# A change to a kernel

A Trainium2 kernel in raw Bass for eight cores. Each change is traced through the code before it is run; then its result is given, and at the end why.

## The inputs

From the reference program:

~~~python
D_MODEL = 1024
BATCH = 8
SEQ = 2048
DEPTH = 2
N_MIXERS = 2
GMLP_CHUNK = 128
GMLP_WIDTH = 2 * D_MODEL
GMLP_GROUPS = 8
GMLP_GROUP_DIM = GMLP_WIDTH // GMLP_GROUPS
N_HEADS = 8
HEAD_DIM = D_MODEL // N_HEADS
MOBA_BLOCK = 256
MOBA_TOPK = 3
MOBA_QCHUNK = 16
ROPE_THETA = 10000.0
D_FF = 2816
CONV_WIDTH = 3
EPS = 1e-6
NEG_INF = -1e30
N_A_LAYERS = (DEPTH + 1) // 2
N_B_LAYERS = DEPTH // 2
def setup_inputs(seed: int = 0) -> dict:
    key = jax.random.key(seed)
    ks = jax.random.split(key, 16)
    f32 = jnp.float32
    nrm = lambda k, shape, s: jax.random.normal(k, shape, f32) * s
    return {
        "x": nrm(ks[0], (BATCH, SEQ, D_MODEL), 1.0),
        "mix_norm": 1.0 + nrm(ks[1], (DEPTH, D_MODEL), 0.05),
        "a_w_in": nrm(ks[2], (N_A_LAYERS, D_MODEL, 2 * GMLP_WIDTH), D_MODEL ** -0.5),
        "a_v_gain": 1.0 + nrm(ks[3], (N_A_LAYERS, GMLP_WIDTH), 0.05),
        "a_w_s": nrm(ks[4], (N_A_LAYERS, GMLP_GROUPS, GMLP_CHUNK, GMLP_CHUNK), GMLP_CHUNK ** -0.5),
        "a_b_s": 1.0 + nrm(ks[5], (N_A_LAYERS, GMLP_GROUPS, GMLP_CHUNK), 0.1),
        "a_w_out": nrm(ks[6], (N_A_LAYERS, GMLP_WIDTH, D_MODEL), GMLP_WIDTH ** -0.5),
        "b_w_qkv": nrm(ks[7], (N_B_LAYERS, D_MODEL, 3 * D_MODEL), D_MODEL ** -0.5),
        "b_w_o": nrm(ks[8], (N_B_LAYERS, D_MODEL, D_MODEL), D_MODEL ** -0.5),
        "ffn_norm": 1.0 + nrm(ks[9], (DEPTH, D_MODEL), 0.05),
        "ffn_w_up": nrm(ks[10], (DEPTH, D_MODEL, 2 * D_FF), D_MODEL ** -0.5),
        "ffn_conv_w": nrm(ks[11], (DEPTH, CONV_WIDTH, 2 * D_FF), CONV_WIDTH ** -0.5),
        "ffn_conv_b": nrm(ks[12], (DEPTH, 2 * D_FF), 0.02),
        "ffn_w_down": nrm(ks[13], (DEPTH, D_FF, D_MODEL), D_FF ** -0.5),
        "final_norm": 1.0 + nrm(ks[14], (D_MODEL,), 0.05),
    }
~~~

## The kernel

This version passes the check below. Parts that the changes do not touch are left out, as marked.

~~~python
import numpy as np
import concourse.bass as bass
import concourse.mybir as mybir
from concourse.bass_utils import run_bass_kernel_spmd
F32 = mybir.dt.float32
BF16 = mybir.dt.bfloat16
I32 = mybir.dt.int32
AF = mybir.ActivationFunctionType
ALU = mybir.AluOpType
AX = mybir.AxisListType
D = 1024
SEQ = 2048
NB = 8
DFF = 2816
EPS = 1e-6
ROPE_THETA = 10000.0
BIG = 3.0e38
SLOTS = 4
C_GAIN = 0
C_VG = 40
C_CW = 56
C_CB = C_CW + 264
C_WS = C_CB + 88
C_BB = C_WS + 1024
NCONST = C_BB + 1024
def slab_defs():
# ... lines 27 to 32 left out
    for dc in range(8):
# ... lines 34 to 40 left out
    for h in range(8):
        d[f"Wqk{h}"] = 8 * 2 * 128
        d[f"Wvh{h}"] = 8 * 128
    for hg in range(2):
        for dh in range(2):
            d[f"Wob{hg}_{dh}"] = 4 * 4 * 128
    return d
def slab_offsets():
    offs = {}
    o = 0
    for k, n in slab_defs().items():
        offs[k] = (o, n)
        o += n
    return offs, o
class Signal:
    def __init__(self, nc, name, steps, by=1):
        self.sem = nc.alloc_semaphore(name)
        self.at = {step: by * (n + 1) for n, step in enumerate(steps)}
        self.last = by * len(self.at)
NORMS = (0, 2, 1, 3, 4)
HALVES = range(2)
TILES = range(4)
CHUNKS = range(8)
HEADS = range(8)
STEPS = [(t, n) for t in TILES for n in range(2 * t + 2)]
NS = len(STEPS)
UNITS = [("k", 0), ("k", 1), ("k", 2), ("k", 3), ("q", 2), ("q", 3), ("q", 0), ("q", 1), ("v", 0), ("v", 1), ("v", 2), ("v", 3)]
AHEAD = 2
def first_col(t, n):
    return 256 if n == 2 * t + 1 else 0
def masked_cols(t, n):
    if t < 2 or n > 2 * t:
        return None
    return (256, 512) if n == 2 * t else (0, 512)
def chunks_in(h, i):
    if h == 7:
        return []
    first = i + sum(STEPS[k][1] == 0 for k in range(i))
    return [first, first + 1] if STEPS[i][1] == 0 else [first]
OUT_IN_LAST = {4: (0, 0, 2), 5: (0, 2, 4), 6: (0, 4, 6), 7: (0, 6, 7), 8: (0, 7, 8),
               9: (1, 0, 2), 10: (1, 2, 4), 11: (1, 4, 5), 12: (1, 5, 6), 13: (1, 6, 7), 14: (1, 7, 8),
               15: (2, 0, 2), 16: (2, 2, 4), 17: (2, 4, 6), 18: (2, 6, 7), 19: (2, 7, 8)}
def extras_in(h, i):
    x = []
    if i == 0 and h == 0:
        x.append(("flip", 0))
    if i == (1 if h == 7 else 0) and h not in (0, 4):
        x.append(("out", h - 1, 3))
    if i == 3:
        x.append(("out", h, 0))
    if i == 8:
        x.append(("out", h, 1))
    if i == (13 if h == 7 else 15):
        x.append(("out", h, 2))
    if h < 7 and i == 13:
        x.append(("gate", h + 1))
    if h < 7 and i == 17:
        x.append(("flip", h + 1))
    if h == 7 and i in OUT_IN_LAST:
        tt, a, b = OUT_IN_LAST[i]
        x += [("wo", 1, tt, dc) for dc in range(a, b)]
    return x
def extras_behind(h):
    if h % 4 != 3:
        return []
    early = [("wo", 0, tt, dc) for tt in range(3) for dc in range(8)] if h == 3 else []
    return early + [("out", h, 3)] + [("wo", h // 4, 3, dc) for dc in range(8)]
def bank_users():
    order = [("unit", 0, u) for u in range(12)] + [("gate", 0)]
    for h in range(8):
        for i in range(NS):
            order += [("unit", h + 1, c // 2) for c in chunks_in(h, i) if c % 2 == 0]
            order += extras_in(h, i)
        order += extras_behind(h)
    bank, before, last = {}, {}, {}
    b = 1
    for user in order:
        b = user[2] % 2 if user[0] == "unit" else 1 - b
        bank[user], before[user], last[b] = b, last.get(b), user
    return bank, before
BANK, BEFORE = bank_users()
def bank_done_before(h, i):
    t, n = STEPS[i]
    if n == 2 * t + 1:
        return h, t, 0
    if n == 0 and t > 0:
        return h, t - 1, 1
    if n == 0 and h > 0:
        return h - 1, 3, 1
    return None
def step_ahead(h, i, by):
    g = h * NS + i + by
    return (g // NS, g % NS) if g < 8 * NS else None
def slab_order():
    seq = []
# ... lines 136 to 139 left out
    def ffn(l):
        for G in range(2):
            yield from (("Wup%d_%d" % (l, G * 11 + j), 0) for j in range(11))
            yield from (("Wd%d_%d_%d" % (l, G, dc), 0) for dc in CHUNKS)
    seq += ffn(0)
    for h in HEADS:
        seq += [("Wqk%d" % h, 0), ("Wvh%d" % h, 0)]
        if h == 4:
# ... lines 148 to 151 left out
def build_nc():
    nc = bass.Bass("TRN2", target_bir_lowering=False)
    offs, WTOT = slab_offsets()
    xT_d = nc.dram_tensor("xT", [8, 128, SEQ], F32, kind="ExternalInput").ap()
    consts_d = nc.dram_tensor("consts", [128, NCONST], F32, kind="ExternalInput").ap()
    wts_d = nc.dram_tensor("wts", [128, WTOT], F32, kind="ExternalInput").ap()
    out_d = nc.dram_tensor("outT", [8, 128, SEQ], F32, kind="ExternalOutput").ap()
    tab_d = nc.dram_tensor("ropetab", [2, 128, SEQ], F32, kind="Internal").ap()
    mask_d = nc.dram_tensor("maskrows", [8, 8, 1024], BF16, kind="Internal").ap()
    SB_LIMIT = 227328
    sb_off = [16512]
    def alloc(name, shape, dt, at=None):
        n = 2 if dt == BF16 else 4
        for s_ in shape[1:]:
            n *= s_
        off = sb_off[0] if at is None else at
        off = (off + 63) // 64 * 64
        assert off + n <= SB_LIMIT, (name, off, n)
        t = nc.alloc_sbuf_tensor_at(name, list(shape), dt, offset=off)
        if at is None:
            sb_off[0] = off + n
        return t
# ... lines 174 to 177 left out
    ident = alloc("ident", [128, 128], BF16)
# ... lines 179 to 183 left out
    ARENA = sb_off[0]
# ... lines 185 to 205 left out
    R = 3
# ... lines 207 to 212 left out
    attnT = alloc("attnT", [128, 4, SEQ], BF16)
# ... lines 214 to 237 left out
    an = alloc("an", [128, 2, 2, 2, 128], BF16, at=late + 4096)
    cm = alloc("cm", [128, 2, 256], BF16, at=wsb_at)
    pair = [nc.alloc_psum_tensor("pair%d" % i, [128, 2, 512], F32) for i in range(2)]
    single = [nc.alloc_psum_tensor("pb%d" % i, [128, 512], F32) for i in range(4, 8)]
# ... lines 242 to 244 left out
    O_STEP = 132
    def sig(name, steps, by=1):
        return Signal(nc, name, steps, by)
    SLABS = slab_order()
    SLAB_AT = {key: i for i, key in enumerate(SLABS)}
    w_landed = [sig("w_landed%d" % s, [i for i in range(len(SLABS)) if i % SLOTS == s], 16) for s in range(SLOTS)]
    def slab(name, turn=0):
        i = SLAB_AT[(name, turn)]
        return wslots[i % SLOTS], w_landed[i % SLOTS].sem, w_landed[i % SLOTS].at[i]
# ... lines 254 to 259 left out
    iota_done = sig("iota_done", ["io_f", "pcol", "tpos", "cm", "blk"])
    setup = sig("setup", ["ident", "ones", "eps", "msk", "wsb", "half", "freq0", "sign"]
                + ["%s%d" % (w, i) for w in ("sin", "cos") for i in range(6)] + ["signed", "cm", "elig", "negb", "ones_v0", "ones_v1"])
    table = sig("table", ["freq", "sin", "cos"])
    sq_act = sig("sq_act", [(g, c) for g in NORMS for c in (0, 2, 4, 6)])
    sq_dve = sig("sq_dve", [(g, c) for g in NORMS for c in (1, 3, 5, 7)])
    stat_mm = sig("stat_mm", [(g, c, tt) for g in NORMS for c in CHUNKS for tt in TILES])
    rs_ln = sig("rs_ln", [(g, tt) for g in NORMS for tt in TILES])
    rs_ok = sig("rs_ok", [(g, tt) for g in NORMS for tt in TILES])
    y_ok = sig("y_ok", [(g, tt, c) for g in NORMS[:-1] for tt in TILES for c in CHUNKS])
    fin_ok = sig("fin_ok", [(c, tt) for c in CHUNKS for tt in TILES])
    VB = [(half, vb, ch) for half in HALVES for vb in range(4) for ch in CHUNKS]
    UT = [(half, fc, tt) for half in HALVES for fc in range(16) for tt in range(2)]
    WO = [(half, dc, tt) for half in HALVES for dc in CHUNKS for tt in range(2)]
# ... lines 274 to 278 left out
    LG = [(l, G) for l in range(2) for G in range(2)]
    UP = [(l, G, n) for l, G in LG for n in range(44)]
    DN = [(l, G, dc, tt) for l, G in LG for dc in CHUNKS for tt in TILES]
# ... lines 282 to 287 left out
    HU = [(h, u) for h in HEADS for u in range(12)]
    RU = [(h, u) for h in HEADS for u in range(8)]
    ST = [(h, i) for h in HEADS for i in range(NS)]
    OB = [(h, t, x) for h in HEADS for t in TILES for x in range(2)]
    OT = [(h, t) for h in HEADS for t in TILES]
    WB = [(hg, tt, dc) for hg in range(2) for tt in TILES for dc in CHUNKS]
    unit_mm = sig("unit_mm", HU)
    r1_ok, rope_ok = sig("r1_ok", RU), sig("rope_ok", RU)
    r2_ok = sig("r2_ok", RU, 2)
    vh_ok = sig("vh_ok", [(h, u) for h in HEADS for u in range(8, 12)])
    km_sum, km_ok, gate_mm, flip_mm, mrow_ok = (sig(n, HEADS) for n in ("km_sum", "km_ok", "gate_mm", "flip_mm", "mrow_ok"))
    gate = sig("gate", [(h, w) for h in HEADS for w in ("gm", "cmp", "rank", "sel", "nm")])
    mask_out = sig("mask_out", HEADS, 16)
    mask_in2, mask_in3 = sig("mask_in2", HEADS, 32), sig("mask_in3", HEADS, 32)
    score_mm, p_exp, pv_mm = sig("score_mm", ST), sig("p_exp", ST), sig("pv_mm", ST)
    p_own = sig("p_own", [(h, i) for h, i in ST if STEPS[i][1] >= 2 * STEPS[i][0]])
    p_sel = sig("p_sel", [(h, i) for h, i in ST if masked_cols(*STEPS[i])])
    rec_ok, an_ok = sig("rec_ok", OB), sig("an_ok", OB)
    turn_mm, at_ok = sig("turn_mm", OT), sig("at_ok", OT)
    wb_mm, wb_add = sig("wb_mm", WB), sig("wb_add", WB)
    slab_done = {}
    for half in HALVES:
        for vb in range(4):
            for kh in range(2):
                slab_done["Wv%d_%d" % (vb, kh), half] = (v_mm, (half, vb, 7))
        for fc in range(16):
            slab_done["Wu%d" % fc, half] = (u_mm, (half, fc, 1))
        for dc in CHUNKS:
            slab_done["Wo%d" % dc, half] = (wo_mm, (half, dc, 1))
    for l, G in LG:
        for j in range(11):
            slab_done["Wup%d_%d" % (l, G * 11 + j), 0] = (up_mm, (l, G, 4 * j + 3, "u"))
        for dc in CHUNKS:
            slab_done["Wd%d_%d_%d" % (l, G, dc), 0] = (dn_mm, (l, G, dc, 3))
    for h in HEADS:
        slab_done["Wqk%d" % h, 0] = (unit_mm, (h, 7))
        slab_done["Wvh%d" % h, 0] = (unit_mm, (h, 11))
    for hg in range(2):
        for dh in range(2):
            slab_done["Wob%d_%d" % (hg, dh), 0] = (wb_mm, (hg, 3, dh * 4 + 3))
    before_norm = {2: wo_add, 1: dn_add, 3: wb_add, 4: dn_add}
    h_done = {2: wo_add.last, 1: dn_add.at[0, 1, 7, 3], 3: wb_add.last, 4: dn_add.last}
    def ts(tt):
        return slice(tt * 512, (tt + 1) * 512)
    def gain(g, c):
        return cst[:, C_GAIN + g * 8 + c:C_GAIN + g * 8 + c + 1]
    def cw(l, chunk, k):
        o = C_CW + (l * 44 + chunk) * 3 + k
        return cst[:, o:o + 1]
    def cb(l, chunk):
        o = C_CB + l * 44 + chunk
        return cst[:, o:o + 1]
    def bank_of(*user):
        return a_bank[BANK[user]]
    scale = float(128 ** -0.5)
    def pe_norm(e, g):
        if g in before_norm:
            e.wait_ge(before_norm[g].sem, h_done[g])
        else:
            e.wait_ge(setup.sem, setup.at["ones"])
        for c in CHUNKS:
            if c % 2 == 0:
                e.wait_ge(sq_act.sem, sq_act.at[g, c])
            else:
                e.wait_ge(sq_dve.sem, sq_dve.at[g, c])
            for tt in TILES:
                e.matmul(pb[tt], lhsT=ones[:, :], rhs=sqb[:, c % 2, ts(tt)], start=c == 0, stop=c == 7).then_inc(stat_mm.sem, 1)
    def pe_gmlp(e):
        for half in HALVES:
            for vb in range(4):
# ... lines 358 to 362 left out
                for ch in CHUNKS:
# ... lines 364 to 371 left out
                    for k in CHUNKS:
                        mm = e.matmul(pb[ch], lhsT=yT[:, k, t0:t0 + 128], rhs=wv[k // 4][:, k % 4, :], start=k == 0, stop=k == 7)
                    mm.then_inc(v_mm.sem, 1)
            for fc in range(16):
                wt, landed, value = slab("Wu%d" % fc, half)
                wu = wt[:, 0:1024].rearrange("p (k c) -> p k c", k=8)
                e.wait_ge(landed, value)
                for tt in range(2):
# ... lines 380 to 384 left out
                    for k in CHUNKS:
                        mm = e.matmul(bu[:, :], lhsT=wu[:, k, :], rhs=yT[:, k, ts(half * 2 + tt)], start=k == 0, stop=k == 7)
                    mm.then_inc(u_mm.sem, 1)
                    if fc >= 2:
                        e.wait_ge(t1_ok.sem, t1_ok.at[half, fc - 2, tt])
# ... lines 390 to 394 left out
                    for c4 in range(4):
                        mm = e.matmul(bs[:, c4 * 128:(c4 + 1) * 128], lhsT=vtm[:, tt * 4 + c4, fc * 128:(fc + 1) * 128],
                                      rhs=wsb[:, fc // 2, :], start=True, stop=True)
                    mm.then_inc(s_mm.sem, 1)
            for dc in CHUNKS:
                wt, landed, value = slab("Wo%d" % dc, half)
                wo = wt[:, 0:2048].rearrange("p (k c) -> p k c", k=16)
                e.wait_ge(landed, value)
                for tt in range(2):
# ... lines 404 to 408 left out
                    for k in range(16):
                        mm = e.matmul(pb[m % 8], lhsT=wo[:, k, :], rhs=uT[:, k, ts(tt)], start=k == 0, stop=k == 15)
                    mm.then_inc(wo_mm.sem, 1)
    def pe_ffn(e, l):
        g = 2 + l
        for G in range(2):
            for j in range(11):
                wt, landed, value = slab("Wup%d_%d" % (l, G * 11 + j))
                wu = wt[:, 0:2048].rearrange("p (k b c) -> p k b c", k=8, b=2)
                e.wait_ge(landed, value)
                for tt in TILES:
                    n = 4 * j + tt
                    if G == 0 and j == 0:
                        e.wait_ge(rs_ln.sem, rs_ln.at[g, 3])
                        e.wait_ge(y_ok.sem, y_ok.at[g, tt, 7])
                    for b, w in enumerate("gu"):
                        bank = (2 * n + b) % 8
                        if n >= 4:
                            e.wait_ge(evac.sem, evac.at[l, G, n - 4, "t" + w])
                        elif G == 1:
                            e.wait_ge(dn_add.sem, dn_add.at[l, 0, 6 + bank // 4, bank % 4])
                        for k in CHUNKS:
                            mm = e.matmul(pb[bank], lhsT=wu[:, k, b, :], rhs=yT[:, k, ts(tt)], start=k == 0, stop=k == 7)
                        mm.then_inc(up_mm.sem, 1)
            for dc in CHUNKS:
                wt, landed, value = slab("Wd%d_%d_%d" % (l, G, dc))
                wd = wt[:, 0:1408].rearrange("p (k c) -> p k c", k=11)
                e.wait_ge(landed, value)
                for tt in TILES:
                    m = 4 * dc + tt
                    if dc == 0:
                        e.wait_ge(act_ok.sem, act_ok.at[l, G, 40 + tt])
                    if dc >= 2:
                        e.wait_ge(dn_add.sem, dn_add.at[l, G, dc - 2, tt])
                    for k in range(11):
                        mm = e.matmul(pb[m % 8], lhsT=wd[:, k, :], rhs=actT[:, k, ts(tt)], start=k == 0, stop=k == 10)
                    mm.then_inc(dn_mm.sem, 1)
    def pe_take(e, *user):
        before = BEFORE[user]
        if before is None:
            return
        what, at = before[0], before[1:]
        if what == "unit" and at[1] < 8:
            e.wait_ge(r1_ok.sem, r1_ok.at[at])
        elif what == "unit":
            e.wait_ge(vh_ok.sem, vh_ok.at[at])
        elif what == "gate":
            e.wait_ge(gate.sem, gate.at[at[0], "gm"])
        elif what == "flip":
            e.wait_ge(mrow_ok.sem, mrow_ok.at[at[0]])
        elif what == "out":
            e.wait_ge(at_ok.sem, at_ok.at[at])
        else:
            e.wait_ge(wb_add.sem, wb_add.at[at])
    def pe_chunk(e, h, c):
        u, half = c // 2, c % 2
        kind, tt = UNITS[u]
        bank = bank_of("unit", h, u)
        if c == 0:
            wt, landed, value = slab("Wqk%d" % h)
            e.wait_ge(landed, value)
        if c == 16:
            wt, landed, value = slab("Wvh%d" % h)
            e.wait_ge(landed, value)
        if half == 0:
            if h == 0 and kind != "v":
                e.wait_ge(rs_ln.sem, rs_ln.at[1, 3])
                e.wait_ge(y_ok.sem, y_ok.at[1, tt, 7])
            pe_take(e, "unit", h, u)
        if kind == "v":
            wvh = slab("Wvh%d" % h)[0][:, 0:1024].rearrange("p (k c) -> p k c", k=8)
            for c4 in range(2 * half, 2 * half + 2):
                tch = tt * 4 + c4
                for k in CHUNKS:
                    mm = e.matmul(bank[:, c4 * 128:(c4 + 1) * 128], lhsT=yT[:, k, tch * 128:(tch + 1) * 128], rhs=wvh[:, k, :],
                                  start=k == 0, stop=k == 7)
        else:
            wqk = slab("Wqk%d" % h)[0][:, 0:2048].rearrange("p (k b c) -> p k b c", k=8, b=2)
            for k in range(4 * half, 4 * half + 4):
                mm = e.matmul(bank[:, :], lhsT=wqk[:, k, "qk".index(kind), :], rhs=yT[:, k, ts(tt)], start=k == 0, stop=k == 7)
        if half == 1:
            mm.then_inc(unit_mm.sem, 1)
    def pe_gate(e, h):
        pe_take(e, "gate", h)
        e.wait_ge(km_ok.sem, km_ok.at[h])
        for a in range(8):
            mm = e.matmul(bank_of("gate", h)[:, a * 8:(a + 1) * 8], lhsT=qT[h % 2][:, (8 + a) * 128:(9 + a) * 128], rhs=kmb[:, :],
                          start=True, stop=True)
        mm.then_inc(gate_mm.sem, 1)
    def pe_flip_mask(e, h):
        pe_take(e, "flip", h)
        e.wait_ge(gate.sem, gate.at[h, "nm"])
        rows = bank_of("flip", h)[0:8, :].bitcast(BF16)
        for a in range(8):
            mm = e.transpose(rows[:, a * 128:(a + 1) * 128], nm[:, a, :], ident[:, :])
        mm.then_inc(flip_mm.sem, 1)
    def pe_turn_out(e, h, t):
        pe_take(e, "out", h, t)
        e.wait_ge(an_ok.sem, an_ok.at[h, t, 1])
        turned = bank_of("out", h, t)[:, :].bitcast(BF16)
        for ql in range(4):
            mm = e.transpose(turned[:, ql * 128:(ql + 1) * 128], an[:, t % 2, ql // 2, ql % 2, :], ident[:, :])
        mm.then_inc(turn_mm.sem, 1)
    def pe_wo(e, hg, tt, dc):
        wt, landed, value = slab("Wob%d_%d" % (hg, dc // 4))
        wo = wt[:, (dc % 4) * 512:(dc % 4 + 1) * 512].rearrange("p (k c) -> p k c", k=4)
        if tt == 0 and dc % 4 == 0:
            e.wait_ge(landed, value)
        if dc == 0:
            e.wait_ge(at_ok.sem, at_ok.at[hg * 4 + 3, tt])
        pe_take(e, "wo", hg, tt, dc)
        for k in range(4):
            mm = e.matmul(bank_of("wo", hg, tt, dc)[:, :], lhsT=wo[:, k, :], rhs=attnT[:, k, ts(tt)], start=k == 0, stop=k == 3)
        mm.then_inc(wb_mm.sem, 1)
    def pe_extra(e, what, *at):
        if what == "gate":
            pe_gate(e, *at)
        elif what == "flip":
            pe_flip_mask(e, *at)
        elif what == "out":
            pe_turn_out(e, *at)
        else:
            pe_wo(e, *at)
    def pe_score(e, h, i):
        t, n = STEPS[i]
        c0, s, g = first_col(t, n), h % 2, h * NS + i
        if i == 0:
            e.wait_ge(rope_ok.sem, rope_ok.at[h, 7])
        if g >= 2:
            e.wait_ge(p_exp.sem, p_exp.at[(g - 2) // NS, (g - 2) % NS])
        for j in range(2):
            kt = 2 * n + j
            mm = e.matmul(pair[g % 2][:, j, c0:512], lhsT=kT[s][:, kt * 128:(kt + 1) * 128],
                          rhs=qT[s][:, t * 512 + c0:(t + 1) * 512], start=True, stop=True)
        mm.then_inc(score_mm.sem, 1)
    def pe_pv(e, h, i):
        t, n = STEPS[i]
        s, p = h % 2, pT[(h * NS + i) % 3]
        if masked_cols(t, n):
            e.wait_ge(p_sel.sem, p_sel.at[h, i])
        elif n >= 2 * t:
            e.wait_ge(p_own.sem, p_own.at[h, i])
        else:
            e.wait_ge(p_exp.sem, p_exp.at[h, i])
        if n == 2 * t:
            e.wait_ge(vh_ok.sem, vh_ok.at[h, 8 + t])
        for x in range(2):
            if n == 0 and h * 4 + t > 0:
                before = h * 4 + t - 1
                e.wait_ge(an_ok.sem, an_ok.at[before // 4, before % 4, x])
            for j in range(2):
                kt = 2 * n + j
                for qi in range(2):
                    ql = 2 * x + qi
                    if kt <= 4 * t + ql:
                        mm = e.matmul(o_bank[x][:, qi * O_STEP:qi * O_STEP + 129], lhsT=p[:, j, ql * 128:(ql + 1) * 128],
                                      rhs=vh[s][:, kt, 0:129], start=kt == 0 and qi == 0, stop=kt == 4 * t + ql, skip_group_check=True)
        mm.then_inc(pv_mm.sem, 1)
    def pe_attn(e):
        for c in range(24):
            pe_chunk(e, 0, c)
        pe_gate(e, 0)
        for i in range(AHEAD):
            pe_score(e, 0, i)
        for h in HEADS:
            for i in range(NS):
                ahead = step_ahead(h, i, AHEAD)
# ... lines 576 to 584 left out
    def act_norm(e, g):
        for c in (0, 2, 4, 6):
# ... lines 587 to 591 left out
            if c >= 2:
                e.wait_ge(stat_mm.sem, stat_mm.at[g, c - 2, 3])
            e.activation(out=sqb[:, 0, :], in_=hT[:, c, :], func=AF.Square).then_inc(sq_act.sem, 1)
        for tt in TILES:
            e.wait_ge(stat_mm.sem, stat_mm.at[g, 7, tt])
            if g == 0 and tt == 0:
                e.wait_ge(setup.sem, setup.at["eps"])
            e.activation(out=rs[:, ts(tt)], in_=pb[tt], func=AF.Ln, scale=1.0 / D, bias=epst[:, :]).then_inc(rs_ln.sem, 1)
            e.wait_ge(rs_ln.sem, rs_ln.at[g, tt])
            e.activation(out=rs[:, ts(tt)], in_=rs[:, ts(tt)], func=AF.Exp, scale=-0.5).then_inc(rs_ok.sem, 1)
    def act_tables(e):
        e.wait_ge(setup.sem, setup.at["sign"])
        e.activation(out=s_pcol[:, 2:3], in_=s_pcol[:, 2:3], func=AF.Exp, scale=-float(np.log(ROPE_THETA)) / 64.0).then_inc(table.sem, 1)
        for w, dst in (("sin", s_sin), ("cos", s_cos)):
            e.wait_ge(setup.sem, setup.at[w + "5"])
            e.activation(out=dst[:, :], in_=dst[:, :], func=AF.Sin).then_inc(table.sem, 1)
    def act_gmlp(e):
        for half in HALVES:
# ... lines 610 to 613 left out
            for vb in range(4):
                for ch in CHUNKS:
                    e.wait_ge(v_mm.sem, v_mm.at[half, vb, ch])
                    v = vtm[:, ch, vb * 512:(vb + 1) * 512]
                    e.activation(out=v, in_=pb[ch], func=AF.Gelu_apprx_tanh).then_inc(v_gelu.sem, 1)
                    e.wait_ge(v_gelu.sem, v_gelu.at[half, vb, ch])
                    e.activation(out=junk[:, :], in_=v, func=AF.Square, accum_out=ssq[:, ch, vb:vb + 1]).then_inc(v_sq.sem, 1)
            e.wait_ge(ss_sum.sem, ss_sum.at[half])
            e.activation(out=rv[:, :], in_=ss[:, :], func=AF.Sqrt, scale=1.0 / 2048, bias=epst[:, :]).then_inc(rv_sqrt.sem, 1)
            for fc in range(16):
                for tt in range(2):
                    e.wait_ge(u_mm.sem, u_mm.at[half, fc, tt])
                    e.activation(out=uT[:, fc, ts(tt)], in_=pb[(4 * fc + 2 * tt) % 8], func=AF.Gelu_apprx_tanh).then_inc(u_gelu.sem, 1)
    def act_ffn(e, l):
        for G in range(2):
            for n in range(44):
                j, tt, i = n // 4, n % 4, (44 * G + n) % R
                jj, c0 = G * 11 + j, 2 + 512 * (n % 4)
                for b, w, a, t, chunk in ((0, "g", ag, tg, jj), (1, "u", au, tu, 22 + jj)):
                    bank = pb[(2 * n + b) % 8]
                    e.wait_ge(up_mm.sem, up_mm.at[l, G, n, w])
                    if n >= 3:
                        e.wait_ge(tap.sem, tap.at[l, G, n - 3, w + "0"])
                    elif G == 1:
                        e.wait_ge(tap.sem, tap.at[l, 0, 43, w + "0"])
                    e.activation(out=a[:, c0:c0 + 512], in_=bank[:, :], func=AF.Copy).then_inc(evac.sem, 1)
                    if n >= 3:
                        e.wait_ge(act_ok.sem, act_ok.at[l, G, n - 3])
                    elif G == 1:
                        e.wait_ge(act_ok.sem, act_ok.at[l, 0, 41 + n])
                    e.activation(out=t[:, i, :], in_=bank[:, :], func=AF.Identity, scale=cw(l, chunk, 2), bias=cb(l, chunk)).then_inc(evac.sem, 1)
                if n > 0:
                    act_gate(e, l, G, n - 1)
            act_gate(e, l, G, 43)
    def act_gate(e, l, G, n):
        i = (44 * G + n) % R
        e.wait_ge(tap.sem, tap.at[l, G, n, "g0"])
        e.activation(out=tg[:, i, :], in_=tg[:, i, :], func=AF.Gelu_apprx_tanh).then_inc(gate_gelu.sem, 1)
    def act_unit(e, h, u):
        kind, tt = UNITS[u]
        if kind == "v":
            e.wait_ge(unit_mm.sem, unit_mm.at[h, u])
            e.activation(out=vh[h % 2][:, tt * 4:(tt + 1) * 4, 0:128], in_=bank_of("unit", h, u)[:, :].rearrange("p (a c) -> p a c", a=4),
                         func=AF.Copy).then_inc(vh_ok.sem, 1)
    def act_exp(e, h, i):
        c0, g = first_col(*STEPS[i]), h * NS + i
        e.wait_ge(score_mm.sem, score_mm.at[h, i])
        if g >= 3:
            e.wait_ge(pv_mm.sem, pv_mm.at[(g - 3) // NS, (g - 3) % NS])
        e.activation(out=pT[g % 3][:, :, c0:512], in_=pair[g % 2][:, :, c0:512], func=AF.Exp, scale=scale).then_inc(p_exp.sem, 1)
    def act_turned(e, h, t):
        e.wait_ge(turn_mm.sem, turn_mm.at[h, t])
        if h == 4:
            e.wait_ge(wb_mm.sem, wb_mm.at[0, t, 7])
        e.activation(out=attnT[:, h % 4, ts(t)], in_=bank_of("out", h, t)[:, :].bitcast(BF16)[:, 0:512], func=AF.Copy).then_inc(at_ok.sem, 1)
    def act_attn(e):
        for u in range(12):
            act_unit(e, 0, u)
        for i in range(AHEAD):
            act_exp(e, 0, i)
        for h in HEADS:
            for i in range(NS):
                ahead = step_ahead(h, i, AHEAD)
                if ahead:
                    act_exp(e, *ahead)
                for c in chunks_in(h, i):
                    if c % 2 == 1:
                        act_unit(e, h + 1, c // 2)
                for extra in extras_in(h, i):
                    if extra[0] == "out":
                        act_turned(e, *extra[1:])
            for extra in extras_behind(h):
                if extra[0] == "out":
                    act_turned(e, *extra[1:])
    def dve_setup(e):
        e.wait_ge(iota_done.sem, iota_done.at["io_f"])
        e.tensor_single_scalar(out=ident[:, :], in_=io_f[:, 0:128], scalar=0.0, op=ALU.is_equal).then_inc(setup.sem, 1)
        e.memset(ones[:, :], 1.0).then_inc(setup.sem, 1)
        e.memset(epst[:, :], EPS).then_inc(setup.sem, 1)
        e.tensor_single_scalar(out=msk[:, :], in_=io_f[:, 0:128], scalar=0.0, op=ALU.is_ge).then_inc(setup.sem, 1)
        e.wait_ge(setup.sem, setup.at["msk"])
        e.wait_ge(cst_in.sem, cst_in.last)
        e.tensor_tensor(out=wsb[:, :, :], in0=cst[:, C_WS:C_WS + 1024].rearrange("p (g t) -> p g t", g=8),
                        in1=msk[:, :].unsqueeze(1).to_broadcast([128, 8, 128]), op=ALU.mult).then_inc(setup.sem, 1)
        e.wait_ge(iota_done.sem, iota_done.at["pcol"])
        e.tensor_single_scalar(out=s_pcol[:, 1:2], in_=s_pcol[:, 0:1], scalar=64.0, op=ALU.is_ge).then_inc(setup.sem, 1)
        e.wait_ge(setup.sem, setup.at["half"])
        e.scalar_tensor_tensor(out=s_pcol[:, 2:3], in0=s_pcol[:, 1:2], scalar=-64.0, in1=s_pcol[:, 0:1], op0=ALU.mult,
                               op1=ALU.add).then_inc(setup.sem, 1)
        e.tensor_scalar(out=s_pcol[:, 3:4], in0=s_pcol[:, 1:2], scalar1=-2.0, scalar2=1.0, op0=ALU.mult, op1=ALU.add).then_inc(setup.sem, 1)
        c1 = 6.28125
        c2 = float(2 * np.pi - c1)
        e.wait_ge(iota_done.sem, iota_done.at["tpos"])
        e.wait_ge(table.sem, table.at["freq"])
        for w, dst, shift in (("sin", s_sin, 0.0), ("cos", s_cos, float(np.pi / 2))):
            e.tensor_scalar(out=dst[:, :], in0=s_tpos[:, :], scalar1=s_pcol[:, 2:3], scalar2=shift, op0=ALU.mult, op1=ALU.add).then_inc(setup.sem, 1)
            e.wait_ge(setup.sem, setup.at[w + "0"])
            e.tensor_scalar(out=s_ktmp[:, :], in0=dst[:, :], scalar1=float(1.0 / (2 * np.pi)), scalar2=None, op0=ALU.mult).then_inc(setup.sem, 1)
            e.wait_ge(setup.sem, setup.at[w + "1"])
            e.tensor_copy(out=s_kf[:, :], in_=s_ktmp[:, :]).then_inc(setup.sem, 1)
            e.wait_ge(setup.sem, setup.at[w + "2"])
            e.scalar_tensor_tensor(out=dst[:, :], in0=s_kf[:, :], scalar=-c1, in1=dst[:, :], op0=ALU.mult, op1=ALU.add).then_inc(setup.sem, 1)
            e.wait_ge(setup.sem, setup.at[w + "3"])
            e.scalar_tensor_tensor(out=dst[:, :], in0=s_kf[:, :], scalar=-c2, in1=dst[:, :], op0=ALU.mult, op1=ALU.add).then_inc(setup.sem, 1)
            e.wait_ge(setup.sem, setup.at[w + "4"])
            e.tensor_scalar(out=dst[:, :], in0=dst[:, :], scalar1=-3.1415925, scalar2=3.1415925, op0=ALU.max, op1=ALU.min).then_inc(setup.sem, 1)
        e.wait_ge(table.sem, table.at["sin"])
        e.tensor_scalar(out=s_sin[:, :], in0=s_sin[:, :], scalar1=s_pcol[:, 3:4], scalar2=None, op0=ALU.mult).then_inc(setup.sem, 1)
    def dve_norm(e, g):
        for c in (1, 3, 5, 7):
            if g in before_norm:
                if c == 1:
                    e.wait_ge(before_norm[g].sem, h_done[g])
            else:
                e.wait_ge(x_in[c].sem, x_in[c].last)
            if c >= 3:
# ... lines 730 to 739 left out
        for tt in TILES:
# ... lines 741 to 744 left out
    def dve_gmlp(e):
        for half in HALVES:
# ... lines 747 to 756 left out
            for fc in range(16):
                gr = fc // 2
                for tt in range(2):
# ... lines 760 to 770 left out
                    e.wait_ge(u_gelu.sem, u_gelu.at[half, fc, tt])
                    e.tensor_tensor(out=uT[:, fc, ts(tt)], in0=t1[:, i, :], in1=uT[:, fc, ts(tt)], op=ALU.mult).then_inc(us_ok.sem, 1)
            for dc in CHUNKS:
                for tt in range(2):
# ... lines 775 to 777 left out
    def dve_ffn(e, l):
# ... lines 779 to 781 left out
        for G in range(2):
# ... lines 783 to 796 left out
            for dc in CHUNKS:
                for tt in TILES:
                    e.wait_ge(dn_mm.sem, dn_mm.at[l, G, dc, tt])
                    e.tensor_tensor(out=hT[:, dc, ts(tt)], in0=pb[(4 * dc + tt) % 8], in1=hT[:, dc, ts(tt)], op=ALU.add).then_inc(dn_add.sem, 1)
    def dve_gate(e, l, G, n):
        i = (44 * G + n) % R
        e.wait_ge(gate_gelu.sem, gate_gelu.at[l, G, n])
        e.wait_ge(tap.sem, tap.at[l, G, n, "u0"])
        e.tensor_tensor(out=actT[:, n // 4, ts(n % 4)], in0=tg[:, i, :], in1=tu[:, i, :], op=ALU.mult).then_inc(act_ok.sem, 1)
    def dve_attn_consts(e):
        e.wait_ge(iota_done.sem, iota_done.at["blk"])
        e.tensor_scalar(out=cm[:, :, :], in0=kf[:, 0:512].rearrange("p (j i) -> p j i", j=2), scalar1=0.0, scalar2=BIG,
                        op0=ALU.is_ge, op1=ALU.mult).then_inc(setup.sem, 1)
        e.tensor_single_scalar(out=elig[:, :, :], in_=kf[:, 512:576].rearrange("p (a b) -> p a b", a=8), scalar=0.0,
                               op=ALU.is_ge).then_inc(setup.sem, 1)
        e.wait_ge(setup.sem, setup.at["elig"])
        e.tensor_scalar(out=negb[:, :, :], in0=elig[:, :, :], scalar1=-1.0, scalar2=1e30, op0=ALU.add, op1=ALU.mult).then_inc(setup.sem, 1)
        for s in range(2):
            e.memset(vh[s][:, :, 128:130], 1.0).then_inc(setup.sem, 1)
    def dve_rope(e, h, u):
        k, cols = h * 8 + u, ts(UNITS[u][1])
        e.wait_ge(unit_mm.sem, unit_mm.at[h, u])
        if k == 0:
            e.wait_ge(cos_in.sem, cos_in.last)
            e.wait_ge(sin_in.sem, sin_in.last)
        if k >= 2:
            e.wait_ge(rope_ok.sem, rope_ok.at[(k - 2) // 8, (k - 2) % 8])
        e.tensor_tensor(out=r2[0:64, k % 2, :], in0=bank_of("unit", h, u)[64:128, :], in1=sinT[64:128, cols], op=ALU.mult).then_inc(r2_ok.sem, 1)
        e.tensor_tensor(out=r2[64:128, k % 2, :], in0=bank_of("unit", h, u)[0:64, :], in1=sinT[0:64, cols], op=ALU.mult).then_inc(r2_ok.sem, 1)
        e.tensor_tensor(out=r1[:, k % 2, :], in0=bank_of("unit", h, u)[:, :], in1=cosT[:, cols], op=ALU.mult).then_inc(r1_ok.sem, 1)
    def dve_unit(e, h, u):
        if u < 8:
            dve_rope(e, h, u)
        if u == 5:
            e.wait_ge(rope_ok.sem, rope_ok.at[h, 3])
            e.reduce_sum(out=km32[:, :], in_=kT[h % 2][:, :].rearrange("p (n t) -> p n t", n=8), axis=AX.X).then_inc(km_sum.sem, 1)
            e.wait_ge(km_sum.sem, km_sum.at[h])
            e.tensor_scalar(out=kmb[:, :], in0=km32[:, :], scalar1=1.0 / 256, scalar2=None, op0=ALU.mult).then_inc(km_ok.sem, 1)
    def dve_gates(e, h):
        e.wait_ge(gate_mm.sem, gate_mm.at[h])
        if h == 0:
            e.wait_ge(setup.sem, setup.at["negb"])
        e.tensor_tensor(out=gm[:, :, :], in0=bank_of("gate", h)[:, 0:64].rearrange("p (a b) -> p a b", a=8), in1=negb[:, :, :],
                        op=ALU.add).then_inc(gate.sem, 1)
        e.wait_ge(gate.sem, gate.at[h, "gm"])
# ... lines 842 to 850 left out
    def dve_mask_rows(e, h):
        e.wait_ge(flip_mm.sem, flip_mm.at[h])
        if h > 0:
            e.wait_ge(mask_out.sem, mask_out.at[h - 1])
        e.tensor_copy(out=mrow[:, :], in_=bank_of("flip", h)[0:8, :].bitcast(BF16)).then_inc(mrow_ok.sem, 1)
    def dve_masks(e, h, i):
        t, n = STEPS[i]
# ... lines 858 to 862 left out
        if masked_cols(t, n):
            a, b = masked_cols(t, n)
            if n == 0:
                mask_in = mask_in2 if t == 2 else mask_in3
                e.wait_ge(mask_in.sem, mask_in.at[h])
            if n == 2 * t:
                rows = (mrep2d if t == 2 else mrep3d)[:, :]
            else:
                rows = (mrep2 if t == 2 else mrep3)[:, n, :]
            e.wait_ge(p_exp.sem, p_exp.at[h, i])
            e.tensor_tensor(out=p[:, :, a:b], in0=p[:, :, a:b], in1=rows.unsqueeze(1).to_broadcast([128, 2, b - a]),
                            op=ALU.min).then_inc(p_sel.sem, 1)
    def dve_normalize(e, h, t, x):
        last = STEPS.index((t, 2 * t + x))
        e.wait_ge(pv_mm.sem, pv_mm.at[h, last])
        tiles = o_bank[x][:, 0:2 * O_STEP].rearrange("p (a c) -> p a c", a=2)
        n = h * 4 + t
        if n > 0:
            e.wait_ge(an_ok.sem, an_ok.at[(n - 1) // 4, (n - 1) % 4, x])
        if n > 1:
            e.wait_ge(turn_mm.sem, turn_mm.at[(n - 2) // 4, (n - 2) % 4])
        e.reciprocal(out=rec[:, x, :], in_=tiles[:, :, 128]).then_inc(rec_ok.sem, 1)
        e.wait_ge(rec_ok.sem, rec_ok.at[h, t, x])
        e.tensor_tensor(out=an[:, t % 2, x, :, :], in0=tiles[:, :, 0:128], in1=rec[:, x, :].unsqueeze(2).to_broadcast([128, 2, 128]),
                        op=ALU.mult).then_inc(an_ok.sem, 1)
    def dve_wo(e, hg, tt, dc):
        e.wait_ge(wb_mm.sem, wb_mm.at[hg, tt, dc])
        if hg == 1:
            e.wait_ge(wb_add.sem, wb_add.at[0, tt, dc])
        e.tensor_tensor(out=hT[:, dc, ts(tt)], in0=bank_of("wo", hg, tt, dc)[:, :], in1=hT[:, dc, ts(tt)], op=ALU.add).then_inc(wb_add.sem, 1)
    def dve_extra(e, what, *at):
        if what == "gate":
            dve_gates(e, *at)
        elif what == "flip":
            dve_mask_rows(e, *at)
        elif what == "wo":
            dve_wo(e, *at)
    def dve_attn(e):
        for u in range(12):
            dve_unit(e, 0, u)
        dve_gates(e, 0)
        dve_masks(e, 0, 0)
        for h in HEADS:
            for i in range(NS):
                done = bank_done_before(h, i)
                if done and not (h == 4 and i == 0):
                    dve_normalize(e, *done)
                after = step_ahead(h, i, 1)
                if after:
                    dve_masks(e, *after)
                for c in chunks_in(h, i):
                    if c % 2 == 1:
                        dve_unit(e, h + 1, c // 2)
                for extra in extras_in(h, i):
                    dve_extra(e, *extra)
            if h % 4 == 3:
                dve_normalize(e, h, 3, 1)
            for extra in extras_behind(h):
                dve_extra(e, *extra)
    def pool_program(e):
        issued = [0]
        def load_through(key, ahead=SLOTS - 1):
            while issued[0] < min(SLAB_AT[key] + 1 + ahead, len(SLABS)):
                i = issued[0]
                name = SLABS[i][0]
                o, ne = offs[name]
                if i >= SLOTS:
                    done, step = slab_done[SLABS[i - SLOTS]]
                    e.wait_ge(done.sem, done.at[step])
                e.dma_start(out=wslots[i % SLOTS][:, 0:ne], in_=wts_d[:, o:o + ne]).then_inc(w_landed[i % SLOTS].sem, 16)
                issued[0] += 1
        load_through(("Wv0_0", 0))
        e.iota(io_f[:, :], pattern=[[1, 256]], base=0, channel_multiplier=-1, allow_small_or_imprecise_dtypes=True).then_inc(iota_done.sem, 1)
        e.iota(s_pcol[:, 0:1], pattern=[[0, 1]], base=0, channel_multiplier=1, allow_small_or_imprecise_dtypes=True).then_inc(iota_done.sem, 1)
        e.iota(s_tpos[:, :], pattern=[[1, SEQ]], base=0, channel_multiplier=0, allow_small_or_imprecise_dtypes=True).then_inc(iota_done.sem, 1)
        load_through(("Wd0_1_7", 0))
        e.wait_ge(dn_add.sem, h_done[1])
        e.iota(kf[:, 0:512].rearrange("p (j i) -> p j i", j=2), pattern=[[-128, 2], [1, 256]], base=0, channel_multiplier=-1,
               allow_small_or_imprecise_dtypes=True).then_inc(iota_done.sem, 1)
        e.iota(kf[:, 512:576].rearrange("p (a b) -> p a b", a=8), pattern=[[1, 8], [-2, 8]], base=6, channel_multiplier=0,
               allow_small_or_imprecise_dtypes=True).then_inc(iota_done.sem, 1)
        for h in HEADS:
            load_through(("Wqk%d" % h, 0))
            for u in range(8):
# ... lines 947 to 950 left out
                e.wait_ge(r1_ok.sem, r1_ok.at[h, u])
                e.wait_ge(r2_ok.sem, r2_ok.at[h, u])
                e.tensor_tensor(out=(qT if kind == "q" else kT)[h % 2][:, ts(tt)], in0=r1[:, k % 2, :], in1=r2[:, k % 2, :],
                                op=ALU.add).then_inc(rope_ok.sem, 1)
            load_through(("Wvh%d" % h, 0))
        load_through(("Wd1_1_7", 0))
    def sp_program(e):
        e.dma_start(out=cst[:, :], in_=consts_d).then_inc(cst_in.sem, 16)
        for c in CHUNKS:
            e.dma_start(out=hT[:, c, :], in_=xT_d[c]).then_inc(x_in[c].sem, 16)
        e.wait_ge(setup.sem, setup.at["signed"])
        e.dma_start(out=tab_d[0], in_=s_sin[:, :]).then_inc(tab_out.sem, 16)
        e.wait_ge(table.sem, table.at["cos"])
        e.dma_start(out=tab_d[1], in_=s_cos[:, :]).then_inc(tab_out.sem, 16)
        e.wait_ge(tab_out.sem, tab_out.last)
        e.wait_ge(dn_add.sem, h_done[1])
        e.dma_start(out=sinT[:, :], in_=tab_d[0]).then_inc(sin_in.sem, 16)
        e.dma_start(out=cosT[:, :], in_=tab_d[1]).then_inc(cos_in.sem, 16)
        for h in HEADS:
            e.wait_ge(mrow_ok.sem, mrow_ok.at[h])
            e.dma_start(out=mask_d[h], in_=mrow[:, :]).then_inc(mask_out.sem, 16)
            e.wait_ge(mask_out.sem, mask_out.at[h])
            if h > 0:
                e.wait_ge(p_sel.sem, p_sel.at[h - 1, STEPS.index((2, 4))])
            e.dma_start(out=mrep2[:, :, :], in_=mask_d[h][0:4, 0:512].partition_broadcast(128)).then_inc(mask_in2.sem, 16)
            e.dma_start(out=mrep2d[:, :], in_=mask_d[h][4, 256:512].partition_broadcast(128)).then_inc(mask_in2.sem, 16)
            if h > 0:
                e.wait_ge(p_sel.sem, p_sel.at[h - 1, STEPS.index((3, 6))])
            e.dma_start(out=mrep3[:, :, :], in_=mask_d[h][0:6, 512:1024].partition_broadcast(128)).then_inc(mask_in3.sem, 16)
            e.dma_start(out=mrep3d[:, :], in_=mask_d[h][6, 768:1024].partition_broadcast(128)).then_inc(mask_in3.sem, 16)
        for c in CHUNKS:
            e.wait_ge(fin_ok.sem, fin_ok.at[c, 3])
            e.dma_start(out=out_d[c], in_=hT[:, c, :]).then_inc(out_done.sem, 16)
        e.wait_ge(out_done.sem, out_done.last)
    with nc.Block() as block:
        @block.tensor
        def _(e):
            pe_norm(e, 0)
            pe_gmlp(e)
            pe_norm(e, 2)
            pe_ffn(e, 0)
            pe_norm(e, 1)
            pe_attn(e)
            pe_norm(e, 3)
            pe_ffn(e, 1)
            pe_norm(e, 4)
        @block.scalar
        def _(e):
            act_tables(e)
            act_norm(e, 0)
            act_gmlp(e)
            act_norm(e, 2)
            act_ffn(e, 0)
            act_norm(e, 1)
            act_attn(e)
            act_norm(e, 3)
            act_ffn(e, 1)
            act_norm(e, 4)
        @block.vector
        def _(e):
            dve_setup(e)
            dve_norm(e, 0)
            dve_gmlp(e)
            dve_norm(e, 2)
            dve_ffn(e, 0)
            dve_attn_consts(e)
            dve_norm(e, 1)
            dve_attn(e)
            dve_norm(e, 3)
            dve_ffn(e, 1)
            dve_norm(e, 4)
        @block.gpsimd
        def _(e):
            pool_program(e)
        @block.sync
        def _(e):
            sp_program(e)
    return nc
def _kpc(w, nk):
    C = w.shape[1]
    return np.ascontiguousarray(w.reshape(nk, 128, C).transpose(1, 0, 2))
# ... lines 1032 to 1034 left out
    def put(name, arr):
        o, n = offs[name]
        wts[:, o:o + n] = arr.reshape(128, n)
# ... lines 1038 to 1045 left out
    for dc in range(8):
# ... lines 1047 to 1065 left out
    for hg in range(2):
# ... lines 1067 to 1102 left out
~~~

## The check

Each version is built for the chip and then run in the instruction-level simulator with its race detector on. The run must end, and the outputs must be finite and agree with the reference within bounds. A version can fail by a data race, a semaphore race, a deadlock, NaN or inf, wrong values, a read of memory that it has not written, or a refusal by the build. The simulator fills memory that was never written with NaN and refuses most reads of bytes that still belong to an earlier tile.

## Change 1, to the kernel above

~~~diff
--- before.py
+++ after.py
@@ -84,14 +84,6 @@
     x = []
     if i == 0 and h == 0:
         x.append(("flip", 0))
-    if i == (1 if h == 7 else 0) and h not in (0, 4):
-        x.append(("out", h - 1, 3))
-    if i == 3:
-        x.append(("out", h, 0))
-    if i == 8:
-        x.append(("out", h, 1))
-    if i == (13 if h == 7 else 15):
-        x.append(("out", h, 2))
     if h < 7 and i == 13:
         x.append(("gate", h + 1))
     if h < 7 and i == 17:
@@ -104,7 +96,7 @@
     if h % 4 != 3:
         return []
     early = [("wo", 0, tt, dc) for tt in range(3) for dc in range(8)] if h == 3 else []
-    return early + [("out", h, 3)] + [("wo", h // 4, 3, dc) for dc in range(8)]
+    return early + [("wo", h // 4, 3, dc) for dc in range(8)]
 def bank_users():
     order = [("unit", 0, u) for u in range(12)] + [("gate", 0)]
     for h in range(8):
@@ -303,7 +295,7 @@
     p_own = sig("p_own", [(h, i) for h, i in ST if STEPS[i][1] >= 2 * STEPS[i][0]])
     p_sel = sig("p_sel", [(h, i) for h, i in ST if masked_cols(*STEPS[i])])
     rec_ok, an_ok = sig("rec_ok", OB), sig("an_ok", OB)
-    turn_mm, at_ok = sig("turn_mm", OT), sig("at_ok", OT)
+    at_ok = [sig("at_ok%d" % t, HEADS, 64) for t in TILES]
     wb_mm, wb_add = sig("wb_mm", WB), sig("wb_add", WB)
     slab_done = {}
     for half in HALVES:
@@ -456,8 +448,6 @@
             e.wait_ge(gate.sem, gate.at[at[0], "gm"])
         elif what == "flip":
             e.wait_ge(mrow_ok.sem, mrow_ok.at[at[0]])
-        elif what == "out":
-            e.wait_ge(at_ok.sem, at_ok.at[at])
         else:
             e.wait_ge(wb_add.sem, wb_add.at[at])
     def pe_chunk(e, h, c):
@@ -502,20 +492,13 @@
         for a in range(8):
             mm = e.transpose(rows[:, a * 128:(a + 1) * 128], nm[:, a, :], ident[:, :])
         mm.then_inc(flip_mm.sem, 1)
-    def pe_turn_out(e, h, t):
-        pe_take(e, "out", h, t)
-        e.wait_ge(an_ok.sem, an_ok.at[h, t, 1])
-        turned = bank_of("out", h, t)[:, :].bitcast(BF16)
-        for ql in range(4):
-            mm = e.transpose(turned[:, ql * 128:(ql + 1) * 128], an[:, t % 2, ql // 2, ql % 2, :], ident[:, :])
-        mm.then_inc(turn_mm.sem, 1)
     def pe_wo(e, hg, tt, dc):
         wt, landed, value = slab("Wob%d_%d" % (hg, dc // 4))
         wo = wt[:, (dc % 4) * 512:(dc % 4 + 1) * 512].rearrange("p (k c) -> p k c", k=4)
         if tt == 0 and dc % 4 == 0:
             e.wait_ge(landed, value)
         if dc == 0:
-            e.wait_ge(at_ok.sem, at_ok.at[hg * 4 + 3, tt])
+            e.wait_ge(at_ok[tt].sem, at_ok[tt].at[hg * 4 + 3])
         pe_take(e, "wo", hg, tt, dc)
         for k in range(4):
             mm = e.matmul(bank_of("wo", hg, tt, dc)[:, :], lhsT=wo[:, k, :], rhs=attnT[:, k, ts(tt)], start=k == 0, stop=k == 3)
@@ -525,8 +508,6 @@
             pe_gate(e, *at)
         elif what == "flip":
             pe_flip_mask(e, *at)
-        elif what == "out":
-            pe_turn_out(e, *at)
         else:
             pe_wo(e, *at)
     def pe_score(e, h, i):
@@ -661,11 +642,6 @@
         if g >= 3:
             e.wait_ge(pv_mm.sem, pv_mm.at[(g - 3) // NS, (g - 3) % NS])
         e.activation(out=pT[g % 3][:, :, c0:512], in_=pair[g % 2][:, :, c0:512], func=AF.Exp, scale=scale).then_inc(p_exp.sem, 1)
-    def act_turned(e, h, t):
-        e.wait_ge(turn_mm.sem, turn_mm.at[h, t])
-        if h == 4:
-            e.wait_ge(wb_mm.sem, wb_mm.at[0, t, 7])
-        e.activation(out=attnT[:, h % 4, ts(t)], in_=bank_of("out", h, t)[:, :].bitcast(BF16)[:, 0:512], func=AF.Copy).then_inc(at_ok.sem, 1)
     def act_attn(e):
         for u in range(12):
             act_unit(e, 0, u)
@@ -679,12 +655,6 @@
                 for c in chunks_in(h, i):
                     if c % 2 == 1:
                         act_unit(e, h + 1, c // 2)
-                for extra in extras_in(h, i):
-                    if extra[0] == "out":
-                        act_turned(e, *extra[1:])
-            for extra in extras_behind(h):
-                if extra[0] == "out":
-                    act_turned(e, *extra[1:])
     def dve_setup(e):
         e.wait_ge(iota_done.sem, iota_done.at["io_f"])
         e.tensor_single_scalar(out=ident[:, :], in_=io_f[:, 0:128], scalar=0.0, op=ALU.is_equal).then_inc(setup.sem, 1)
@@ -880,7 +850,7 @@
         if n > 0:
             e.wait_ge(an_ok.sem, an_ok.at[(n - 1) // 4, (n - 1) % 4, x])
         if n > 1:
-            e.wait_ge(turn_mm.sem, turn_mm.at[(n - 2) // 4, (n - 2) % 4])
+            e.wait_ge(at_ok[(n - 2) % 4].sem, at_ok[(n - 2) % 4].at[(n - 2) // 4])
         e.reciprocal(out=rec[:, x, :], in_=tiles[:, :, 128]).then_inc(rec_ok.sem, 1)
         e.wait_ge(rec_ok.sem, rec_ok.at[h, t, x])
         e.tensor_tensor(out=an[:, t % 2, x, :, :], in0=tiles[:, :, 0:128], in1=rec[:, x, :].unsqueeze(2).to_broadcast([128, 2, 128]),
@@ -966,6 +936,13 @@
         e.wait_ge(dn_add.sem, h_done[1])
         e.dma_start(out=sinT[:, :], in_=tab_d[0]).then_inc(sin_in.sem, 16)
         e.dma_start(out=cosT[:, :], in_=tab_d[1]).then_inc(cos_in.sem, 16)
+        def turn_out(h, t):
+            if h == 4:
+                e.wait_ge(wb_mm.sem, wb_mm.at[0, t, 7])
+            for ql in range(4):
+                e.wait_ge(an_ok.sem, an_ok.at[h, t, ql // 2])
+                e.dma_start(out=attnT[:, h % 4, t * 512 + ql * 128:t * 512 + (ql + 1) * 128], in_=an[:, t % 2, ql // 2, ql % 2, :],
+                            transpose=True).then_inc(at_ok[t].sem, 16)
         for h in HEADS:
             e.wait_ge(mrow_ok.sem, mrow_ok.at[h])
             e.dma_start(out=mask_d[h], in_=mrow[:, :]).then_inc(mask_out.sem, 16)
@@ -978,6 +955,11 @@
                 e.wait_ge(p_sel.sem, p_sel.at[h - 1, STEPS.index((3, 6))])
             e.dma_start(out=mrep3[:, :, :], in_=mask_d[h][0:6, 512:1024].partition_broadcast(128)).then_inc(mask_in3.sem, 16)
             e.dma_start(out=mrep3d[:, :], in_=mask_d[h][6, 768:1024].partition_broadcast(128)).then_inc(mask_in3.sem, 16)
+            if h > 0:
+                turn_out(h - 1, 3)
+            for t in range(3):
+                turn_out(h, t)
+        turn_out(7, 3)
         for c in CHUNKS:
             e.wait_ge(fin_ok.sem, fin_ok.at[c, 3])
             e.dma_start(out=out_d[c], in_=hT[:, c, :]).then_inc(out_done.sem, 16)
~~~

### Trace

1. The diff, in order.
- `extras_in`: the four "out" entries go; gate, flip and wo entries stay.
- `extras_behind`: `("out", h, 3)` goes; the "wo" lists stay. `bank_users` recomputes `BANK` and `BEFORE` for the two `a_bank` PSUM banks.
- Signals: `turn_mm` and the single `at_ok` go; four signals `at_ok[t]` come, stepping by 64 per head.
- `pe_take`, `pe_turn_out`, `pe_extra`: the "out" branches and transposes go.
- `pe_wo`: its wait becomes `at_ok[tt].at[hg * 4 + 3]`.
- `act_turned` and its two call loops go.
- `dve_normalize`: the wait on `turn_mm` becomes a wait on `at_ok` of n-2.
- `sp_program`: `turn_out` issues four transposing DMAs from `an` into `attnT`, called at four places.

2. Is a shared bank still alternated correctly? A unit uses bank `u % 2`, and any extra takes the other bank. Evaluating `chunks_in`: i=0 gives [0,1], i=2 gives [3,4], i=6 gives [8,9], i=12 gives [15,16], i=13 gives [17], i=17 gives [21], i=18 gives [22], i=19 gives [23].
- The gate at i=13 follows chunk 17, so unit 8 (bank 0) is complete; the gate takes bank 1, whose last user is unit 7, guarded by `r1_ok`.
- Unit 9 (chunk 18) takes bank 1 after the gate and waits `gate.at[..., "gm"]`, which the vector engine raises at its own i=13.
- The flip at i=17 follows chunk 21, the end of unit 10 (bank 0); it takes bank 1 after unit 9, guarded by `vh_ok`. Unit 11 then waits `mrow_ok`.
- For head 0, the flip at i=0 takes bank 1 after unit (0,11), following the completed unit (1,0).
No extra lands on the bank of a half-filled unit, so `pe_take` never waits on its own future.

3. Wo banks. In `extras_behind(3)` the last unit is (4,11) on bank 1, so wo(0,0,0) takes bank 0 after unit (4,10), guarded by `vh_ok`; the next takes bank 1 after unit (4,11). After 32 wo groups the last bank is 1, and unit (5,0) takes bank 0 after wo(0,3,6), waiting `wb_add`. In head 7 the first wo follows unit (7,11) likewise. The vector engine adds in the same list order. This closes.

4. Is the transpose the same function? The old code put `an[:, t%2, ql//2, ql%2, :]` transposed into columns `ql*128` of the tile, then copied to `ts(t)` of slot `h % 4`. The new destination is `t * 512 + ql * 128`, 128 wide, same slot, same source. Channel becomes partition and query becomes column. Values match.

5. Legality. Both sides are BF16, [128, 128], in SBUF; `an` starts at an offset rounded to 64 bytes and slices at 256-byte steps, and `attnT` slices at multiples of 256 bytes. The Trainium skill's DMA page requires HWDGE, an SBUF destination, 2-byte dtype, partitions a multiple of 16 and 32-byte alignment; SP issue meets all of them. The skill's table of transpose paths gives SBUF as the xbar's target. The remaining doubt is a builder rule on an SBUF source, which the skill does not list as forbidden.

6. Can two transposing streams overlap? The same page warns that transposes from different streams corrupt each other. Printed transposing DMAs come only from `e` in `sp_program`; pool's `dma_start` of slabs is plain, and the scalar engine issues none in the printed lines. One stream only.

7. Semaphore arithmetic. `at_ok[t]` receives 4 × 16 = 64 per head; head 0 is met at 64, head 3 at 256, head 7 at 512. A partial count from one DMA says nothing about its bytes, but each wait asks for every increment issued so far. Can increments of head h+1 fill in for missing ones of head h? With n = 4h+t, `turn_out(h+1, t)` needs `an_ok` of n+4, and the vector engine reaches that only after normalize n+2, which waits for `at_ok` of n in full. Example: (1,0) is n=4; normalize n=2 waited `at_ok[0] >= 64`. So increments of successive heads are separated.
The waits by `pe_wo` at 256: head 4's increments on that t come after `wb_mm.at[0, t, 7]`, which follows the tensor engine's wait. The wait at 512 is the final value. No semaphore race.

8. Is `an` overwritten under a transpose? Normalize n writes `an[:, t % 2, x]`; the last reader of that half is n-2. The line `e.wait_ge(at_ok[(n - 2) % 4].sem, ...at[(n - 2) // 4])` waits for DMA completion, not issue. For n=2 it is `at_ok[0]` at 64; for n=31, (7,1), `at_ok[1]` at 512. Reads are ordered behind `an_ok.at[h, t, ql // 2]`, one wait per half.

9. Is `attnT` overwritten under a wo matmul? Slots are reused first at head 4, and `turn_out(4, t)` waits `wb_mm.at[0, t, 7]`; matmuls complete in order, so dc 0..7 are read. Heads 5 to 7 at the same t come later on the sequencer, past that wait. Heads 0 to 2 are covered for wo because the 256 includes them.

10. Can the in-order SP program deadlock? Its order per head is: mask store, two mask loads, `turn_out(h-1,3)`, then (h,0), (h,1), (h,2).
- Head 0: `mrow_ok[0]` arrives at vector i=0; an(0,0) at i=1 and 2. Normalize(0,2,0) at i=11 needs `at_ok[0]` at 64, already issuable.
- Head h to h+1: `turn_out(h,2)` needs `an_ok` from i=12; then `mrow_ok[h+1]` arrives at i=17. `p_sel(h,(3,6))` is step 18, done by `dve_masks` at i=17 before the flip. Mask loads are first needed at i=5 of h+1.
- Normalize(h+1,0,0) at i=1 needs (h,2): issued before the masks. Normalize(h+1,1,0) at i=5 needs (h,3): its `an_ok` is set at i=0 of h+1. No cycle.
- Head 3's end: wo tt=0..2 need transposes issued before the head-4 masks. The tt=3 wo needs `turn_out(3,3)`, behind `mrow_ok[4]` (vector i=17) and `p_sel(3,(3,6))`, both earlier than normalize(3,3,1), which precedes the vector's wo list. `turn_out(4,0)` then needs `wb_mm(0,0,7)`, already passed.
- Head 7: wo tt=0 at i=4 needs an(7,0,1) from vector i=2; tt=1 at i=9 needs i=6; tt=2 at i=15 needs i=12; tt=3 comes after normalize(7,3,1).
The removed "out" entries leave no wait ahead of its producer. The body of the loop in `pe_attn` is partly left out, so its position of extras against `pe_pv` is not relied on beyond a step.

11. Arena reuse. `attnT` and `an` may share bytes with feed-forward buffers. The first transpose follows `an_ok`, which follows `pv_mm` and `p_exp`, hence the earlier work of tensor, scalar and vector. Afterwards the tensor engine has waited every `at_ok[t]` at 512 before its last wo, and the next norm follows `wb_add`. Removing `act_turned` drops no other guard: `act_exp` still waits `pv_mm`, and `act_unit` waits `unit_mm`.

12. Weighing. No fault is found. The riskiest access is the transposing read of `an` against normalize n, closed by the `at_ok` wait on n-2; next is the shared 64-count, closed by step 7. What remains is a builder restriction on SBUF-to-SBUF transposes or an unseen line. The forecast is a pass.

Verdict before the run: it passes the check (chance of passing: 80 in 100).

### Result

The version passed the check. It also gave the right result on a Trainium2 chip.

## Why change 1 passed

A near version failed with a semaphore race:

~~~text
SemaphoreRace: DVE (I-16186) waits for semaphore $171 at_ok >= 64, which can be met by SP (I-19108) (incremented it to 16), SP (I-19110) (incremented it to 32), SP (I-19112) (incremented it to 48), SP (I-19114) (incremented it to 64) and also by SP (I-19116) (incremented it to 80), SP (I-19118) (incremented it to 96), SP (I-19120) (incremented it to 112), SP (I-19122) (incremented it to 128): on hardware the wait may pass after either.
~~~

From that version to this one:

~~~diff
--- before.py
+++ after.py
@@ -296,5 +296,5 @@
     p_sel = sig("p_sel", [(h, i) for h, i in ST if masked_cols(*STEPS[i])])
     rec_ok, an_ok = sig("rec_ok", OB), sig("an_ok", OB)
-    at_ok = sig("at_ok", OT, 64)
+    at_ok = [sig("at_ok%d" % t, HEADS, 64) for t in TILES]
     wb_mm, wb_add = sig("wb_mm", WB), sig("wb_add", WB)
     slab_done = {}
@@ -499,5 +499,5 @@
             e.wait_ge(landed, value)
         if dc == 0:
-            e.wait_ge(at_ok.sem, at_ok.at[hg * 4 + 3, tt])
+            e.wait_ge(at_ok[tt].sem, at_ok[tt].at[hg * 4 + 3])
         pe_take(e, "wo", hg, tt, dc)
         for k in range(4):
@@ -851,5 +851,5 @@
             e.wait_ge(an_ok.sem, an_ok.at[(n - 1) // 4, (n - 1) % 4, x])
         if n > 1:
-            e.wait_ge(at_ok.sem, at_ok.at[(n - 2) // 4, (n - 2) % 4])
+            e.wait_ge(at_ok[(n - 2) % 4].sem, at_ok[(n - 2) % 4].at[(n - 2) // 4])
         e.reciprocal(out=rec[:, x, :], in_=tiles[:, :, 128]).then_inc(rec_ok.sem, 1)
         e.wait_ge(rec_ok.sem, rec_ok.at[h, t, x])
@@ -943,5 +943,5 @@
                 e.wait_ge(an_ok.sem, an_ok.at[h, t, ql // 2])
                 e.dma_start(out=attnT[:, h % 4, t * 512 + ql * 128:t * 512 + (ql + 1) * 128], in_=an[:, t % 2, ql // 2, ql % 2, :],
-                            transpose=True).then_inc(at_ok.sem, 16)
+                            transpose=True).then_inc(at_ok[t].sem, 16)
         for h in HEADS:
             e.wait_ge(mrow_ok.sem, mrow_ok.at[h])
~~~

The easiest place to break is the reuse of `an`. Normalize n writes the half that the transposes of n-2 read, so its wait must mean that those four DMAs have finished. The Trainium skill's DMA page gives the rule: completion is not FIFO per issuing engine, and when DMAs in flight share a semaphore, a later DMA's early increments can fill the count.

The near version had one `at_ok`, and its message shows the result. The DVE wait for 64 is likely that of normalize (0,2,0) on (0,0). It could be met by I-19108 to I-19114 (to 64), but also by I-19116 to I-19122 (80 to 128), likely the four transposes of (0,1). Normalize n=1 has no `at_ok` wait, so (0,1) may be in flight too; (0,2) may not, which fits the list ending at 128.

Here `at_ok[t]` gives each t its own semaphore. The next increments on `at_ok[0]` come from (1,0), n=4. `turn_out` issues them only after `an_ok` of n=4, which DVE reaches after normalize n=2 has passed `e.wait_ge(at_ok[(n - 2) % 4].sem, ...)`. Only the (0,0) increments can therefore meet 64.

In the kernel before the change, the scalar engine raised `at_ok` through one in-order queue, and the `an` wait was on `turn_mm` from the tensor engine.

The trace in hindsight. The forecast was right. Step 7 decided it: n+4 issues only after normalize n+2 has waited for all of n's increments. Step 8 applies the same wait to the reuse of `an`.

Three counts in the trace are off. Step 1 says `turn_out` is "called at four places". The diff has three: `turn_out(h - 1, 3)`, `turn_out(h, t)` and `turn_out(7, 3)`. Step 10 lists "two mask loads" per head, where `sp_program` issues four, in two pairs (`mrep2` with `mrep2d`, `mrep3` with `mrep3d`). Step 8's "one wait per half" is two, since the `an_ok` wait stands inside the loop over `ql`. Nothing later rests on these counts.

The result settles step 5's doubt about an SBUF source: the build accepted it, and the chip run was right. Step 10 partly rested on left-out `pe_attn` lines, as it said, and step 11's arena reuse on left-out allocations.

To carry over. When a copy by an in-order engine becomes DMAs that raise one semaphore, check for each wait whether a later group's DMAs can raise the semaphore before it passes and before all the increments it counts have arrived. If so, give the groups separate semaphores, and trace that a semaphore's next group is issued only after the waits on its previous group, or after all the increments of that group.
